# A change to a kernel

A Trainium2 kernel in Tile. Each change is traced through the code before it is run; then its result is given, and at the end why.

## The inputs

From the reference program:

~~~python
D_MODEL = 1024
BATCH = 1
SEQ = 128
DEPTH = 1
DEC_BATCH = 1
DEC_SEQ = 2048
PAST_LEN = 128
GRID_W = 64
W_BR = 512
N_BRANCH = 3
H_A = 4
DK = 128
DV = 128
CONV_K = 3
DELTA_CHUNK = 64
G_B = 4
CH_B = W_BR // G_B
CHUNK_B = 128
G_C = 4
CH_C = W_BR // G_C
N_IN = 3 * W_BR + 4 * H_A + 6 * W_BR + N_BRANCH * D_MODEL
EPS = 1e-6
kernel_name = 'hybrid_delta_sgu_fourier_flow_step'
_drawn_inputs = setup_inputs
def setup_inputs(seed: int = 0) -> dict:
    key = jax.random.key(seed)
    ks = jax.random.split(key, 24)
    nrm = lambda k, s: jax.random.normal(k, s, jnp.float32)
    dt = jnp.exp(jax.random.uniform(ks[8], (DEPTH, 2, H_A), jnp.float32) * (np.log(0.1) - np.log(0.001)) + np.log(0.001))
    return {
        'x_prompt': nrm(ks[0], (BATCH, SEQ, D_MODEL)),
        'x_sample': nrm(ks[1], (DEC_BATCH, DEC_SEQ, D_MODEL)),
        'state_delta': 0.5 * nrm(ks[2], (DEC_BATCH, DEPTH, 2, H_A, DK, DV)),
        'c': nrm(ks[3], (DEC_BATCH, D_MODEL)),
        'c_ctx': nrm(ks[4], (D_MODEL,)),
        'ln_g': 1.0 + 0.05 * nrm(ks[5], (DEPTH, D_MODEL)),
        'w_ada': 0.5 * D_MODEL ** -0.5 * nrm(ks[6], (DEPTH, D_MODEL, 3 * D_MODEL)),
        'b_ada': 0.02 * nrm(ks[7], (DEPTH, 3 * D_MODEL)),
        'w_in': D_MODEL ** -0.5 * nrm(ks[9], (DEPTH, D_MODEL, N_IN)),
        'conv_w': CONV_K ** -0.5 * nrm(ks[10], (DEPTH, CONV_K, 3 * W_BR)),
        'a_log': jnp.log(jax.random.uniform(ks[11], (DEPTH, 2, H_A), jnp.float32, 1.0, 16.0)),
        'dt_bias': dt + jnp.log(-jnp.expm1(-dt)),
        'o_norm_g': 1.0 + 0.05 * nrm(ks[12], (DEPTH, DV)),
        'sgu_norm_g': 1.0 + 0.05 * nrm(ks[13], (DEPTH, W_BR)),
        'w_spatial': CHUNK_B ** -0.5 * nrm(ks[14], (DEPTH, G_B, CHUNK_B, CHUNK_B)),
        'b_spatial': 1.0 + 0.02 * nrm(ks[15], (DEPTH, G_B, CHUNK_B)),
        'w_branch': W_BR ** -0.5 * nrm(ks[16], (DEPTH, N_BRANCH, W_BR, D_MODEL)),
        'w_out': D_MODEL ** -0.5 * nrm(ks[17], (DEPTH, D_MODEL, D_MODEL)),
        'final_g': 1.0 + 0.05 * nrm(ks[18], (D_MODEL,)),
    }
def setup_inputs(seed=0):
    import zlib
    import numpy as np
    out = dict(_drawn_inputs(seed))
    spreads = {}
    factors = {'state_delta': 4.312, 'o_norm_g': 8.0, 'sgu_norm_g': 8.0, 'b_spatial': 8.0}
    for name, (base, spread) in spreads.items():
        noise = np.random.default_rng([zlib.crc32(name.encode()), seed]).standard_normal(out[name].shape)
        drawn = base * np.exp(spread * noise) if base else spread * noise
        out[name] = __import__('jax').numpy.asarray(drawn.astype(out[name].dtype))
    for name, factor in factors.items():
        out[name] = (out[name] * factor).astype(out[name].dtype)
    return out
~~~

## The kernel

This version passes the check below. Parts that the changes do not touch are left out, as marked.

~~~python
import math
from contextlib import ExitStack
import numpy as np
import concourse.bass as bass
import concourse.tile as tile
from concourse import mybir
from concourse._compat import with_exitstack
F32 = mybir.dt.float32
F16 = mybir.dt.float16
I32 = mybir.dt.int32
BF16 = mybir.dt.bfloat16
AF = mybir.ActivationFunctionType
ALU = mybir.AluOpType
PSUM = bass.MemoryType.PSUM
DRAM = bass.MemoryType.DRAM
AX = mybir.AxisListType
P = 128
D = 1024
KT = 8
NS = 2048
NP = 128
NTOK = NS + NP
NCH = NTOK // P
H = 4
WB = 512
EPS = 1e-6
C_QKV, C_BD, C_ZA, C_U, C_V, C_ZB, C_XC, C_ZC, C_G = 0, 1536, 1552, 2064, 2576, 3088, 3600, 4112, 4624
QUOTA = 1.6
SCAN = 1.39
MT = 0.015
XB = 4
AD = (0, 2, 4, 6)
CQ = 545
FS = 4096.0
TBS = [(0, 512), (512, 512), (1024, 512), (1536, 512), (2048, 128)]
_CONSTS = [
# ... lines 37 to 41 left out
_COFF = {}
# ... lines 43 to 46 left out
_CW = _n
_CF = _COFF["dft2"][0]
# ... lines 49 to 84 left out
    def bd(ms):
        m = np.zeros((P, P))
        for n_, x in enumerate(ms):
            m[n_ * 32:(n_ + 1) * 32, n_ * 32:(n_ + 1) * 32] = x
        return m
# ... lines 90 to 98 left out
def hybrid_flow_kernel(ctx: ExitStack, tc: tile.TileContext, x_prompt, x_sample, state_delta, c, c_ctx, ln_g, w_ada,
# ... lines 100 to 102 left out
    V, A, G, PE, SY = nc.vector, nc.scalar, nc.gpsimd, nc.tensor, nc.sync
    uid, rot = [0], [0]
    def nm(s):
        uid[0] += 1
        return f"{s}_{uid[0]}"
    def pool(stack, name, bufs, **kw):
        return stack.enter_context(tc.tile_pool(name=name, bufs=bufs, **kw))
    def sb(pl, shape, tag, dt=F32, bufs=None):
        kw = {} if bufs is None else {"bufs": bufs}
        return pl.tile(list(shape), dt, tag=tag, name=nm(tag), **kw)
    cp = pool(ctx, "cp", 1)
    xnp = pool(ctx, "xnp", 1)
    wp = pool(ctx, "wp", 2)
# ... lines 116 to 121 left out
    def bank(pl, shape, tag="b"):
        if pl is ps_d:
            rot[0] += 1
            pl = ps_d[rot[0] % 3]
        return pl.tile(list(shape), F32, tag=tag, name=nm(tag))
    def dram(name, shape, dt=F32):
        return drp.tile(list(shape), dt, tag=name, name=name)
# ... lines 129 to 132 left out
    K = {n_: cst[:, a:b] for n_, (a, b) in _COFF.items() if b <= _CF}
# ... lines 134 to 138 left out
    def mm(out, l, r, start=True, stop=True):
        PE.matmul(out, l, r, start=start, stop=stop)
    def mm3(out, l, r):
        mm(out, l[0], r[0], True, False)
        mm(out, l[0], r[1], False, False)
        mm(out, l[1], r[0], False, True)
    def rsqrt(out, ss, mul, w):
        V.tensor_scalar(out, ss, mul, EPS, ALU.mult, ALU.add)
        G.tensor_tensor(out, out, mhalf.to_broadcast([P, w]), ALU.pow)
    def widened(ss, pl, tag):
        sb16 = sb(pl, [P, 1], tag + "b", BF16)
        V.tensor_copy(sb16, ss)
        return sb16
    def scales(ss, pl, tag, sb16=None):
        ps = bank(ps_x, [P, 1])
        mm(ps, ones16, widened(ss, pl, tag) if sb16 is None else sb16)
        t = sb(pl, [P, 4], tag)
        V.tensor_copy(t[:, 0:1], ps)
        h = t[:, 3:4].bitcast(I32)
        V.tensor_scalar(h, t[:, 0:1].bitcast(I32), 24, None, ALU.logical_shift_right)
        V.tensor_scalar(t[:, 1:2].bitcast(I32), h, -8388608.0, 204.0 * 8388608, ALU.mult, ALU.add)
        V.tensor_scalar(t[:, 2:3].bitcast(I32), h, 8388608.0, 50.0 * 8388608, ALU.mult, ALU.add)
        return t[:, 1:2], t[:, 2:3]
    def load_w(src, nkt, cols=P, hi=None, lo=None, tag="w", bufs=5):
        return convert(read_w(src, nkt, cols, tag), nkt, cols, hi, lo, tag, bufs)
    def read_w(src, nkt, cols=P, tag="w"):
        st = sb(wp, [P, nkt, cols], "wst" if cols == P else tag + "st", bufs=2 if cols == P else 1)
        SY.dma_start(st, src.rearrange("(k p) c -> p k c", p=P))
        return st
    def converting(w, st, nkt, cols=P, hi=None, lo=None, tag="w", bufs=5):
        wpool = bwp[0] if tag == "b" else wp
        if tag == "z":
# ... lines 171 to 174 left out
        w.hi = sb(wpool, [P, nkt, cols], tag + "hi", F16, bufs=bufs) if hi is None else hi
        w.lo = sb(wpool, [P, nkt, cols], tag + "lo", F16, bufs=bufs) if lo is None else lo
        ss = sb(wp, [P, 1], "wss", bufs=4)
        A.activation(w.lo, st, AF.Square, accum_out=ss)
# ... lines 179 to 187 left out
        w.inv = sb(wp, [P, 1], "winv", bufs=10)
        V.tensor_mul(w.inv, inv, isx)
        yield
        A.activation(w.hi, st, AF.Copy, scale=s)
        V.scalar_tensor_tensor(w.lo, st, s, w.hi, ALU.mult, ALU.subtract)
    def convert(st, nkt, *args, **kw):
        w = _W()
        for _ in converting(w, st, nkt, *args, **kw):
            pass
        return w
    xh = sb(xnp, [P, KT, NTOK], "xh", F16)
    xl = sb(xnp, [P, KT, NTOK], "xl", F16)
    def gemm_T(ps, w, c0, rh, rl, nkt=KT, start=True, stop=True):
        for k in range(nkt):
            mm(ps, w.hi[:, k, c0:c0 + P], rh[:, k, :], start and k == 0, False)
            mm(ps, w.hi[:, k, c0:c0 + P], rl[:, k, :], False, False)
            mm(ps, w.lo[:, k, c0:c0 + P], rh[:, k, :], False, stop and k == nkt - 1)
            if k % 2:
                pace.part(rh.shape[-1] / 400)
    def gemm_N(ps, lh, ll, w, c0, n, nkt=KT):
        for k in range(nkt):
            mm(ps, lh[:, k, :], w.hi[:, k, c0:c0 + n], k == 0, False)
            mm(ps, lh[:, k, :], w.lo[:, k, c0:c0 + n], False, False)
            mm(ps, ll[:, k, :], w.hi[:, k, c0:c0 + n], False, k == nkt - 1)
    w_in_, w_ada_, b_ada_ = w_in[0], w_ada[0], b_ada[0]
    xs_, xp_ = x_sample[0], x_prompt[0]
    def xrows(t0, n):
        return xs_[t0:t0 + n, :] if t0 < NS else xp_[t0 - NS:t0 - NS + n, :]
# ... lines 216 to 222 left out
        for db in range(KT):
# ... lines 224 to 228 left out
    def read_next():
        if len(wread) < min(len(wdone) - len(wsteps) + 2, len(wlist)):
            src, nkt, tag, bufs = wlist[len(wread)]
            wread.append(read_w(src, nkt))
    def begin():
        i = len(wdone)
        if i >= goal[0] or (wlist[i][2] == "b" and not bwp):
            return False
        if len(wread) == i:
            read_next()
        wdone.append(_W())
        wsteps.append(converting(wdone[i], wread[i], wlist[i][1], tag=wlist[i][2], bufs=wlist[i][3]))
        return True
    def weight_step():
        if wlate[0] > 0:
            wlate[0] -= 1
            if wlate[0] == 0:
                read_next()
        if wsteps or begin():
            if next(wsteps[0], 1):
                wsteps.pop(0)
                wlate[0] = 2
    def fetch(upto):
        goal[0] = max(goal[0], min(upto, len(wlist)))
    def getw(n=1, ahead=0):
        i = wnext[0]
        wnext[0] += n
        fetch(i + n)
        while len(wdone) - len(wsteps) < i + n:
            weight_step()
        fetch(i + n + ahead)
        r = wdone[i:i + n]
        return r[0] if n == 1 else r
    def ahead(n):
        fetch(wnext[0] + n)
    class Pace:
        def __init__(self):
            self.gen, self.acc, self.quota, self.fine, self.given = None, 0.0, 1.0, False, 0.0
        def start(self, gen, quota):
            self.gen, self.acc, self.quota = gen, 0.0, quota
        def part(self, us):
            if self.fine:
                self.given += us
                self.steps(us)
        def tick(self, us):
            weight_step()
            self.steps(us - self.given)
            self.given = 0.0
        def steps(self, us):
            self.acc += us
            while self.gen is not None and self.acc >= self.quota:
                self.acc -= self.quota
                if next(self.gen, 0) == 0:
                    self.gen = None
        def drain(self):
            while self.gen is not None:
                if next(self.gen, 0) == 0:
                    self.gen = None
# ... lines 287 to 298 left out
    NPRM = 65
    prm = sb(p0p, [NPRM, P], "prm", bufs=1)
    pc = sb(cp, [P, NPRM], "pc")
    def columns():
        SY.dma_start(prm[0:8, :], ln_g.rearrange("o (k p) -> (o k) p", p=P))
        SY.dma_start(prm[8:44, :], conv_w[0].rearrange("t (k p) -> (t k) p", p=P))
        SY.dma_start(prm[44:48, :], sgu_norm_g.rearrange("o (k p) -> (o k) p", p=P))
        SY.dma_start(prm[48:49, :], o_norm_g)
        SY.dma_start(prm[49:65, :], b_ada[0, 0:2 * D].rearrange("(k p) -> k p", p=P))
        pp = bank(ps_x, [P, NPRM])
        PE.transpose(pp, prm, ident[:NPRM, :NPRM])
        V.tensor_copy(pc, pp)
# ... lines 311 to 317 left out
    def ada_sum(acc, st, ks, fresh=True):
        for g in range(2):
            for i, k in enumerate(ks):
                if i == 0 and fresh:
                    V.tensor_scalar(acc[:, g, :], st[:, i, :], scT[:, k, g:g + 1], None, ALU.mult)
                else:
                    V.scalar_tensor_tensor(acc[:, g, :], st[:, i, :], scT[:, k, g:g + 1], acc[:, g, :], ALU.mult, ALU.add)
    pa = bank(ps_x, [P, 16, 2])
    xts = {}
    def load_x(t0, tn):
        xt = sb(p0p, [P, tn // P, D], "xt")
        SY.dma_start(xt, xrows(t0, tn).rearrange("(j p) d -> p j d", p=P))
        xts[t0] = xt
# ... lines 331 to 408 left out
    def h3(ap):
        return ap.rearrange("p (h x) -> p h x", h=H)
    LP = NTOK + 4
# ... lines 412 to 424 left out
    CN = _CW - _CF
    cf = sb(pool(cfs, "cfp", 1), [P, 2, CN], "cf", F16)
    def fourier_consts():
        for c0 in range(0, CN, WB):
            c1 = min(c0 + WB, CN)
            st = sb(ep, [P, c1 - c0], "st", bufs=3)
            SY.dma_start(st, consts[:, _CF + c0:_CF + c1])
            yield
            A.copy(cf[:, 0, c0:c1], st)
            V.tensor_tensor(cf[:, 1, c0:c1], st, cf[:, 0, c0:c1], ALU.subtract)
            yield
    v4s = ExitStack()
    v4p = pool(v4s, "v4p", 1)
    v4.extend(sb(v4p, [P, 4, KT, P], n_, F16) for n_ in ("v4hi", "v4lo"))
    a1 = ExitStack()
    a1p = pool(a1, "a1p", 2)
    def decays():
# ... lines 442 to 459 left out
        NH = 2 * NCH * H
# ... lines 461 to 466 left out
        al = sb(a1p, [P, 2, H], "al", bufs=1)
# ... lines 468 to 474 left out
        A.activation(e0, e0, AF.Exp, scale=-1.0)
# ... lines 476 to 490 left out
        HN = NH // 2
# ... lines 492 to 511 left out
        def rows_of(t):
            if t % 5 in (0, 1):
                row = sb(dq, [P, 2, WB], "dc", bufs=2)
            elif t % 5 == 2:
                row = sb(dx, [P, 1024], "E").rearrange("p (d x) -> p d x", d=2)
            else:
                if t % 5 == 3:
                    xb[0] = sb(dx, [P, 2048], "XB")
                row = xb[0][:, (t % 5 - 3) * 1024:(t % 5 - 2) * 1024].rearrange("p (d x) -> p d x", d=2)
            row = row.rearrange("p d (h i) -> p d h i", h=H)
            for d in range(2):
                SY.dma_start(row[:, d], gamR[d, t * H:(t + 1) * H, :].rearrange("h (o i) -> o h i", o=1).to_broadcast([P, H, P]))
            return row
        def flush(t, row):
            A.activation(row, row, AF.Exp)
            A.dma_start(decD[t], row.rearrange("p d h i -> p d (h i)"))
        xb = [None]
        ready = [rows_of(t) for t in range(3)]
        yield 1
        last = None
# ... lines 532 to 573 left out
    wsn = sb(ep, [P, WB], "st", bufs=3).rearrange("p (g q) -> p g q", g=4)
# ... lines 575 to 585 left out
    GROUPS = [[16], list(range(0, 4)), list(range(4, 8)), list(range(8, 12)), list(range(12, 16))]
# ... lines 587 to 589 left out
    def chunk_off(t):
        return t * P if t < 16 else NS + 2
    def bc(col, n):
        return col.rearrange("p (h o) -> p h o", o=1).to_broadcast([P, H, n])
    d2 = pool(dl, "dqc", 1, side="right")
    def rows(part, t):
        x = sb(d2, [P, H, P], "kq" if part else "qr", bufs=3 if part else 2)
        SY.dma_start(x, qkvD[part * 4:part * 4 + 4, :, chunk_off(t):chunk_off(t) + P].rearrange("h p t -> p h t"))
        return x
    owed = []
    def late(dst, src):
        if owed:
            SY.dma_start(*owed.pop())
        if dst is not None:
            owed.append((dst, src))
    def prep(g, ci, t, nxt, held):
# ... lines 606 to 608 left out
        def turned(part):
            ps = bank(ps_d, [P, WB])
            for h in range(H):
                PE.transpose(ps[:, hs(h)], cur[part][:, h, :], ident)
            return ps
        def norm(ps, i):
            sq = sb(dq, [P, WB], "sq")
            for h in range(H):
                A.activation(sq[:, hs(h)], ps[:, hs(h)], AF.Square, accum_out=ss[:, i, h:h + 1])
            V.tensor_scalar(ss[:, i, :], ss[:, i, :], EPS, None, ALU.add)
            G.tensor_tensor(ss[:, i, :], ss[:, i, :], mhalf.to_broadcast([P, H]), ALU.pow)
        def more(key, make):
            if nxt is not None:
                held[key] = make()
# ... lines 623 to 638 left out
        T = sb(d2, [P, 2, WB], "T", F16)
# ... lines 640 to 678 left out
    def decay_rows(t):
        dc = sb(dq, [P, 2, WB], "dc", bufs=2)
        SY.dma_start(dc, decD[t])
        return dc
    def base_inverse(g):
        nt = len(GROUPS[g])
        nb = 16 * nt
        XB = sb(dx, [P, 2048], "XB")
        X, tmp = XB[:, 0:1024], XB[:, 1024:2048]
        E = sb(dx, [P, 1024], "E")
# ... lines 689 to 694 left out
        for _ in range(8):
# ... lines 696 to 717 left out
    def zeroed(cols, tag):
        t = sb(dq, [P, cols], tag, F16)
        G.memset(t, 0.0)
        return t
    def level(d, t):
# ... lines 723 to 742 left out
        ES = Ef.rearrange("p (h b l w c) -> p h b l w c", h=H, b=4, l=2, w=2)
        wT, wR = 1 - d, d
        rows = lambda a, b: slice(64 * a + 32 * b, 64 * a + 32 * b + 32)
        first, second = slice(64 * a0, 64 * a0 + 64), slice(64 - 64 * a0, 128 - 64 * a0)
# ... lines 747 to 778 left out
        yield R16
        def negated(hi, lo, src):
            A.activation(hi, src, AF.Copy, scale=-1.0 / FS)
            V.scalar_tensor_tensor(lo, src, -1.0 / FS, hi, ALU.mult, ALU.subtract)
# ... lines 783 to 789 left out
        Q = q_hi[0]
# ... lines 791 to 794 left out
        A.activation(Qv[second, 0], ps[second], AF.Copy, scale=1.0 / FS)
# ... lines 796 to 804 left out
    def split(t_, src, scale=1.0):
        A.activation(t_[:, 0, :], src, AF.Copy, scale=scale)
        V.scalar_tensor_tensor(t_[:, 1, :], src, scale, t_[:, 0, :], ALU.mult, ALU.subtract)
# ... lines 808 to 829 left out
    def scan():
# ... lines 831 to 844 left out
        loaded = step_loads(0)
        lev = level(0, 16)
        R = next(lev)
        for _ in range(14):
# ... lines 849 to 857 left out
        for i_, (d, s_, t) in enumerate(order):
            if s_ == 0:
                S = S16 = None
# ... lines 861 to 932 left out
        for _ in att:
# ... lines 934 to 950 left out
        A.activation(of, o, AF.Square, accum_out=oss[0][:, t:t + 1])
# ... lines 952 to 977 left out
        for i_, (g, ci, t) in enumerate(seq):
# ... lines 979 to 999 left out
        for _ in scan():
# ... lines 1001 to 1005 left out
    def silu_unit(ti, w, by=None):
        t0, tn = TBS[ti]
        ps = bank(ps_mm, [P, tn])
        gemm_T(ps, w, 0, xh[:, :, t0:t0 + tn], xl[:, :, t0:t0 + tn])
        sg = sb(ep, [P, tn], "sg", bufs=4)
        with tc.high_priority():
            A.activation(sg, ps, AF.Sigmoid, scale=w.inv)
        with tc.high_priority():
            V.scalar_tensor_tensor(sg, ps, w.inv if by is None else by, sg, ALU.mult, ALU.mult)
        return sg
    def gate_unit(n, g, ti, w, src, sg=None, own=False):
        t0, tn = TBS[ti]
        if sg is None:
            own = True
            sg = silu_unit(ti, w)
        o = sb(ep, [P, tn], "st", bufs=3)
        G.tensor_tensor(o, sg, src, ALU.mult)
        A.activation(sg, o, AF.Square, accum_out=oss[n][:, g * 5 + ti:g * 5 + ti + 1])
        G.dma_start(obD[n][g, :, t0:t0 + tn], o)
        pace.tick(tn / 100 if own else 0.2)
# ... lines 1026 to 1039 left out
    def spatial(t, vn):
        vs = sb(bp, [P, 4, P], "vs", bufs=4)
        ps = bank(ps_x, [P, 4, P])
        for g in range(4):
            mm(ps[:, g, :], vn[:, g, :], wsT[:, g, :])
        for g in range(4):
            V.scalar_tensor_tensor(vs[:, g, :], ps[:, g, :], sgug(g), bsp[:, g, :], ALU.mult, ALU.add)
        vout.append((t, vs))
    def vstore():
        t, vs = vout.pop(0)
        SY.dma_start(vsD[:, :, t * P:(t + 1) * P].rearrange("g p t -> p g t"), vs)
# ... lines 1051 to 1053 left out
        ts = slice(t * P, (t + 1) * P)
# ... lines 1055 to 1061 left out
        sq = sb(ep, [P, WB], "st", bufs=3)
# ... lines 1063 to 1110 left out
    XS, YS, PS_ = 2.0 ** -15, 2.0 ** -3, 2.0 ** -4
    for g in range(4):
        xw, zw = getw(2, 2)
        for gh in range(1):
# ... lines 1115 to 1119 left out
            def columns_of(q, xc):
                if q < 16:
                    ps = bank(ps_x, [P, 4, 64, 2])
                    for i in range(4):
                        mm3(ps[:, i].rearrange("p a b -> p (a b)"), [xc[:, l, i, :] for l in range(2)], K["dft2"])
                    hi, lo = [Y1[:, l, :, 2 * q:2 * q + 8].rearrange("p k (t r) -> p t k r", r=2) for l in range(2)]
                    A.copy(hi, ps)
                    V.tensor_tensor(lo, ps, hi, ALU.subtract)
                    return None
                ps = bank(ps_x, [P, 2 * P])
                mm3(ps, [xc[:, l, 0, :] for l in range(2)], K["dftcs"])
                yp = sb(fp, [P, 2, 4, P], "xc", F16, bufs=2)[:, :, 0:2].rearrange("p l a b -> p l (a b)")
                A.activation(yp[:, 0], ps, AF.Copy, scale=PS_)
                V.scalar_tensor_tensor(yp[:, 1], ps, PS_, yp[:, 0], ALU.mult, ALU.subtract)
                return yp
            prev = None
            for q in range(0, NCH, 4):
                qn = min(4, NCH - q)
                ps = bank(ps_mm, [P, qn, P])
                for i in range(qn):
# ... lines 1140 to 1142 left out
                xc = sb(fp, [P, 2, qn, P], "xc", F16, bufs=2)
                with tc.high_priority():
                    A.activation(xc[:, 0], ps, AF.Copy, scale=XS)
                    V.scalar_tensor_tensor(xc[:, 1], ps, XS, xc[:, 0], ALU.mult, ALU.subtract)
                if prev is not None:
                    columns_of(*prev)
                prev = (q, xc)
                pace.tick(1.5 * qn)
            yv = yT[:, 0:NS].rearrange("p (r k) -> p k r", k=64)
            def rows_in(q4):
                ps = bank(ps_x, [P, 4, P])
                for qq in range(4):
                    pl = q4 * 4 + qq
                    mm3(ps[:, qq, :], [Y1[:, l, pl * 4:pl * 4 + 4, :].rearrange("p a r -> p (a r)") for l in range(2)], K["dfth"])
                X2 = X2s[q4 % 2]
                for part, d_, s_ in ((0, slice(0, 65), slice(0, 65)), (1, slice(1, 64), slice(65, P))):
                    A.copy(X2[:, 0, :, part, d_], ps[:, :, s_])
                    V.tensor_tensor(X2[:, 1, :, part, d_], ps[:, :, s_], X2[:, 0, :, part, d_], ALU.subtract)
                V.tensor_copy(X2[:, :, :, 0, 127:64:-1], X2[:, :, :, 0, 1:64])
                V.tensor_scalar(X2[:, :, :, 1, 127:64:-1], X2[:, :, :, 1, 1:64], -1.0, None, ALU.mult)
                return X2
            def rows_out(q4, X2):
                pu = bank(ps_mm, [P, 4, P])
                for qq in range(4):
                    ca, cb = ("rc", "rms") if qq < 2 else (("rxa", "rxb") if (q4, qq) == (0, 2) else ("rms", "rmc"))
                    for i_, c_ in enumerate((ca, cb)):
                        x_, k_ = [X2[:, l, qq, i_, :] for l in range(2)], K[c_]
                        mm(pu[:, qq, :], x_[0], k_[0], i_ == 0, False)
                        mm(pu[:, qq, :], x_[0], k_[1], False, False)
                        mm(pu[:, qq, :], x_[1], k_[0], False, i_ == 1)
                us = sb(fp, [P, 8, 32], "us", bufs=2)
                A.copy(us.rearrange("p k r -> p (k r)"), pu[:, 2:4].rearrange("p a r -> p (a r)"))
                uc = pu[:, 0:2].rearrange("p a (k r) -> p (a k) r", r=32)
                k0, k1 = max(1, 8 * q4), 8 * q4 + 8
                n0 = k0 - 8 * q4
                V.tensor_tensor(yv[:, k0:k1, :], uc[:, n0:8, :], us[:, n0:8, :], ALU.add)
                V.tensor_tensor(yv[:, 64 - k0:64 - k1:-1, :], uc[:, n0:8, :], us[:, n0:8, :], ALU.subtract)
                if n0:
                    A.copy(yv[:, 0, :], uc[:, 0, :])
                    A.copy(yv[:, 32, :], us[:, 0, :])
            yp = columns_of(*prev)
            fronts, held = [], None
            for q4 in range(5):
                if q4 < 3:
                    fronts.append(silu_unit(q4, zw, zc))
                    pace.tick(4.0)
                nx = rows_in(q4) if q4 < 4 else None
                if held is not None:
                    rows_out(q4 - 1, held)
                    pace.tick(2.5)
                held = nx
                if q4 == 2:
                    ps = bank(ps_x, [P, P])
                    for i_, kc in enumerate(([k_[:, 0:P] for k_ in K["dftcs"]], K["dftms"])):
                        y_ = [yp[:, l, i_ * P:(i_ + 1) * P] for l in range(2)]
                        mm(ps, kc[0], y_[0], i_ == 0, False)
                        mm(ps, kc[0], y_[1], False, False)
                        mm(ps, kc[1], y_[0], False, i_ == 1)
                    A.activation(yT[:, NS:NTOK], ps, AF.Copy, scale=YS / PS_)
            for ti, (t0, tn) in enumerate(TBS):
                gate_unit(2, g, ti, zw, yT[:, t0:t0 + tn], fronts[ti] if ti < 3 else silu_unit(ti, zw, zc), ti > 2)
    fs.close()
# ... lines 1205 to 1207 left out
    HALVES = [(0, 1024, TBS[0:2]), (1024, 1152, TBS[2:])]
    ms_ = ExitStack()
    bwp.append(pool(ms_, "bwp", 1))
    big = pool(ms_, "big", 1)
    o16 = sb(big, [P, 2, 4, NTOK], "big", F16)
    def branch_scale(n, cols):
        ss = sb(ep, [P, 1], "bss2")
        V.tensor_reduce(ss, oss[n][:, 0:cols], AX.X, ALU.add)
        return scales(ss, ep, "bsc")
    def branch_block(n, s, t0, tn):
        for g in range(4):
            st = sb(ep, [P, tn], "st", bufs=3)
            SY.dma_start(st, obD[n][g, :, t0:t0 + tn])
            yield
            A.activation(o16[:, 0, g, t0:t0 + tn], st, AF.Copy, scale=s)
            V.scalar_tensor_tensor(o16[:, 1, g, t0:t0 + tn], st, s, o16[:, 0, g, t0:t0 + tn], ALU.mult, ALU.subtract)
    def merge(n, first, inv, each=None, halves=HALVES, mid=None, then=None):
        steps, sinv = iter(()), None
        for db in range(KT):
            gw, bw = getw(2, 2)
            binv = sb(ep, [P, 2], "binv")
            V.tensor_mul(binv[:, 0:1], inv, bw.inv)
            V.tensor_mul(binv[:, 1:2], binv[:, 0:1], sx)
            if each is not None:
                each(db)
            if db == KT - 1 and then is not None:
                s_, sinv = branch_scale(*then)
            for h0, hn, tbs in halves:
                mrow = sb(big, [P, hn], "mrow", bufs=2)
                if not first:
                    SY.dma_start(mrow, mD[db][:, h0:h0 + hn])
                if each is not None and (n == 0 or db > 3):
                    next(gates, 0)
                for t0, tn in tbs:
                    if first and db == 0:
                        for tb in TBS[0:2] if t0 == 0 else TBS[TBS.index((t0, tn)) + 1:][:1]:
                            for _ in branch_block(n, s1_, *tb):
                                pass
                    ps = bank(ps_mm, [P, tn])
                    gemm_T(ps, gw, 0, xh[:, :, t0:t0 + tn], xl[:, :, t0:t0 + tn])
                    sg = sb(ep, [P, tn], "sg", bufs=4)
                    with tc.high_priority():
                        A.activation(sg, ps, AF.Sigmoid, scale=gw.inv)
                    ps = bank(ps_mm, [P, tn])
                    gemm_T(ps, bw, 0, o16[:, 0, :, t0:t0 + tn], o16[:, 1, :, t0:t0 + tn], nkt=4)
                    mr = mrow[:, t0 - h0:t0 - h0 + tn]
                    if first:
                        with tc.high_priority():
                            V.scalar_tensor_tensor(mr, ps, binv[:, 1:2], sg, ALU.mult, ALU.mult)
                    else:
                        with tc.high_priority():
                            V.scalar_tensor_tensor(sg, ps, binv[:, 1:2], sg, ALU.mult, ALU.mult)
                        G.tensor_tensor(mr, mr, sg, ALU.add)
                    pace.tick(tn * MT)
                    if sinv is not None:
                        for _ in steps:
                            pass
                        steps = branch_block(then[0], s_, t0, tn)
                        next(steps, 0)
                (SY if first else G).dma_start(mD[db][:, h0:h0 + hn], mrow)
                if mid is not None and db == KT - 1:
                    mid(h0)
        for _ in steps:
            pass
        return sinv
    gateD = dram("gate", [2, D])
    def gate_rows():
        for blk in range(4):
            cs = slice(2 * D + blk * 256, 2 * D + (blk + 1) * 256)
            acc = sb(ep, [P, 512], "sg", bufs=4).rearrange("p (g c) -> p g c", g=2)
            for k0 in range(0, KT, 4):
                st = sb(wp, [P, 4, 256], "wst", bufs=2)
                SY.dma_start(st, w_ada_[k0 * P:(k0 + 4) * P, cs].rearrange("(k p) c -> p k c", p=P))
                yield 1
                ada_sum(acc, st, range(k0, k0 + 4), k0 == 0)
                yield 1
            gr = sb(ep, [P, 512], "st", bufs=3)[0:2, 0:256]
# ... lines 1285 to 1290 left out
    gates = gate_rows()
    s1_, inv_ = branch_scale(1, 20)
    inv_ = merge(1, True, inv_, then=(2, 20))
    def finish_delta(db):
        if db == KT - 1:
            pace.drain()
    inv_ = merge(2, False, inv_, finish_delta, then=(0, 17))
    cs_.close()
    orp = pool(ctx, "orp", 1, side="right")
    whi = sb(orp, [P, KT, D], "wohi", F16)
    wlo = sb(orp, [P, KT, D], "wolo", F16)
    wos = sb(orp, [P, KT + 1], "wos")
    twD = dram("tw", [P, 4, 4, 1024], F16)
    wsc = []
    def out_squares(i):
        st = read_w(w_out[0][:, i * P:(i + 1) * P], KT)
        A.activation(sb(orp, [P, KT, P], "t16", F16, bufs=2), st, AF.Square, accum_out=wos[:, i:i + 1])
    def out_pair(j):
        if not wsc:
            V.tensor_reduce(wos[:, KT:KT + 1], wos[:, 0:KT], AX.X, ALU.add)
            wsc.extend(scales(wos[:, KT:KT + 1], orp, "osc"))
        s = wsc[0]
        left, right = [read_w(w_out[0][:, i * P:(i + 1) * P], KT) for i in (j, j + 4)]
        for i, st in ((j, left), (j + 4, right)):
            hi, lo = [w_[:, :, i * P:(i + 1) * P] for w_ in (whi, wlo)]
            A.activation(hi, st, AF.Copy, scale=s)
            V.scalar_tensor_tensor(lo, st, s, hi, ALU.mult, ALU.subtract)
        b11, b21, b12, b22 = left[:, 0:4], left[:, 4:8], right[:, 0:4], right[:, 4:8]
        tf = sb(orp, [P, 4, P], "tf")
        for n, (x_, y_, op_) in enumerate(((b12, b11, ALU.subtract), (b22, b12, ALU.subtract), (tf, b11, ALU.add),
                                           (b21, tf, ALU.subtract))):
            G.tensor_tensor(tf, x_, y_, op_)
            t16 = sb(orp, [P, 2, 4, P], "t16", F16, bufs=2)
            A.activation(t16[:, 0], tf, AF.Copy, scale=s)
            V.scalar_tensor_tensor(t16[:, 1], tf, s, t16[:, 0], ALU.mult, ALU.subtract)
            SY.dma_start(twD[:, n, j], t16.rearrange("p l k c -> p (l k c)"))
    def m_load(t, pl, tag):
        mt = sb(pl, [P, KT, P], tag, bufs=3 if tag == "mt" else 2)
        SY.dma_start(mt, mD[:, :, t * P:(t + 1) * P].rearrange("k p t -> p k t"))
        return mt
    def m_scale(mts):
        jk = sb(orp, [P, KT, P], "t16", F16, bufs=2)
        ss = sb(orp, [P, 3], "mss", bufs=2)
        for i, mt in enumerate(mts):
            A.activation(jk, mt, AF.Square, accum_out=ss[:, i:i + 1])
        if len(mts) > 1:
            V.tensor_add(ss[:, 2:3], ss[:, 0:1], ss[:, 1:2])
        s, inv = scales(ss[:, 2:3] if len(mts) > 1 else ss[:, 0:1], orp, "msc")
        minv = sb(orp, [P, 1], "minv", bufs=3)
        V.tensor_mul(minv, inv, wsc[1])
        return s, minv
    def halved(hi, lo, src, s):
        A.activation(hi, src, AF.Copy, scale=s)
        V.scalar_tensor_tensor(lo, src, s, hi, ALU.mult, ALU.subtract)
    def out_single(t):
        mt = m_load(t, big, "mrow")
        mh, ml = [sb(orp, [P, KT, P], n_, F16) for n_ in ("mh", "ml")]
        with tc.high_priority():
            s, minv = m_scale([mt])
            halved(mh, ml, mt, s)
        return mh, ml, minv
    def pair_sums(ts, pl, tag):
        a, b = [m_load(t, pl, tag) for t in ts]
        s, minv = m_scale([a, b])
        sf = sb(orp, [P, 4, 4, P], "sf")
        a11, a12, a21, a22 = a[:, 0:4], a[:, 4:8], b[:, 0:4], b[:, 4:8]
        G.tensor_tensor(sf[:, 0], a21, a22, ALU.add)
        G.tensor_tensor(sf[:, 1], sf[:, 0], a11, ALU.subtract)
        G.tensor_tensor(sf[:, 2], a11, a21, ALU.subtract)
        G.tensor_tensor(sf[:, 3], a12, sf[:, 1], ALU.subtract)
        return a, b, sf, s, minv
    def pair_operands(i, a, b, sf, s, minv):
        v = xl.rearrange("p k t -> p (k t)")[:, (i % 2) * 7168:(i % 2 + 1) * 7168].rearrange("p (l s k c) -> p l s k c", l=2, s=7, k=4)
        with tc.high_priority():
            halved(v[:, 0, 0:2].rearrange("p s k c -> p (s k) c"), v[:, 1, 0:2].rearrange("p s k c -> p (s k) c"), a, s)
            halved(v[:, 0, 2], v[:, 1, 2], b[:, 4:8], s)
            halved(v[:, 0, 3:7], v[:, 1, 3:7], sf, s)
        return v, minv
    gp, pre = [], []
    def half_gate(i):
        t = sb(ep, [P, 512], "st", bufs=3)
        SY.dma_start(t, gateD[1:2, i * 512:(i + 1) * 512].to_broadcast([P, 512]))
        gp.append(t)
    PAIRS = [(t, t + 1) for t in list(range(8, 16, 2)) + list(range(0, 8, 2))]
    def ahead_out(h0):
        if h0:
            pre.append(out_single(16))
            pre.append(pair_sums(PAIRS[0], wp, "wst"))
            for i in range(2):
                half_gate(i)
    def tail(db):
        if db < 3:
            for i in range(3 * db, min(3 * db + 3, KT)):
                out_squares(i)
        elif db < 7:
            out_pair(db - 3)
        if db == KT - 1:
            for _ in gates:
                pass
    merge(0, False, inv_, tail, HALVES[::-1], ahead_out)
    ms_.close()
    tw = xh.rearrange("p k t -> p (k t)")[:, 0:16384].rearrange("p (n j l k c) -> p n j l k c", n=4, j=4, l=2, k=4)
    for n in (2, 0, 1, 3):
        SY.dma_start(tw[:, n].rearrange("p j l k c -> p j (l k c)"), twD[:, n])
    nxt = pair_operands(0, *pre[1])
    op = pool(ctx, "op", 2)
    def rows_of(t):
        hh = sb(op, [P, D], "hh", bufs=5)
        SY.dma_start(hh, xrows(t * P, P))
        return hh
    h16 = rows_of(16)
    gb = sb(op, [P, D], "gb", bufs=1)
    SY.dma_start(gb, gateD[0:1, :].to_broadcast([P, D]))
    fg = sb(op, [P, D], "fg", bufs=1)
    SY.dma_start(fg, final_g[None, :].to_broadcast([P, D]))
    jk = sb(op, [P, D], "ojk", F16, bufs=1)
    def final(hh, t, sq=None):
        ss2 = sb(op, [P, 1], "hss")
        if sq is None:
            A.activation(jk, hh, AF.Square, accum_out=ss2)
        else:
            V.tensor_add(ss2, sq[:, 0:1], sq[:, 1:2])
        rsqrt(ss2, ss2, 1.0 / D, 1)
        for cs in ([slice(0, D)] if sq is None else [slice(0, 512), slice(512, D)]):
            V.scalar_tensor_tensor(hh[:, cs], hh[:, cs], ss2, fg[:, cs], ALU.mult, ALU.mult)
            SY.dma_start(y_sample[0, t * P:(t + 1) * P, cs] if t < 16 else y_prompt[0, :, cs], hh[:, cs])
    mh, ml, minv = pre[0]
    wo = _W()
    wo.hi, wo.lo = whi, wlo
    for i in range(2):
        cs = slice(i * 512, (i + 1) * 512)
        ps = bank(ps_mm, [P, 512])
        gemm_N(ps, mh, ml, wo, i * 512, 512)
        with tc.high_priority():
            V.scalar_tensor_tensor(gp[i], ps, minv, gp[i], ALU.mult, ALU.mult)
        G.tensor_tensor(h16[:, cs], gp[i], h16[:, cs], ALU.add)
    final(h16, 16)
    def raw(kk, cc):
        return lambda l, k: (whi, wlo)[l][:, 4 * kk + k, 512 * cc:512 * cc + 512]
    def mixed(n):
        return lambda l, k: tw[:, n, :, l, k, :]
    L, R = slice(0, 512), slice(512, D)
    for i_, (ta, tb) in enumerate(PAIRS):
        end = i_ == len(PAIRS) - 1
        v, minv = nxt
        ha, hb = rows_of(ta), rows_of(tb)
        part = sb(op, [P, 2], "part")
        def gated(dst, src, cs):
            with tc.high_priority():
                V.scalar_tensor_tensor(dst, src, minv, gb[:, cs], ALU.mult, ALU.mult)
        def added(hh, src, cs, last=False):
            (V if last else G).tensor_tensor(hh[:, cs], src, hh[:, cs], ALU.add)
        def temp():
            return sb(ep, [P, 512], "sg", bufs=4)
        def formed(slot, w, even):
            ps = bank(ps_mm if even else ps_d, [P, 512])
            for k in range(4):
                mm(ps, v[:, 0, slot, k, :], w(0, k), k == 0, False)
                mm(ps, v[:, 0, slot, k, :], w(1, k), False, False)
                mm(ps, v[:, 1, slot, k, :], w(0, k), False, k == 3)
            return ps
        def kept(ps):
            t = temp()
            with tc.high_priority():
                A.copy(t, ps)
            return t
        def joined(dst, ps, other):
            with tc.high_priority():
                V.tensor_tensor(dst, ps, other, ALU.add)
            return dst
        u1 = kept(formed(0, raw(0, 0), True))
        u2 = joined(temp(), formed(4, mixed(2), False), u1)
        c11 = joined(u1, formed(1, raw(1, 0), True), u1)
        gated(c11, c11, L)
        added(ha, c11, L)
        u5 = kept(formed(3, mixed(0), False))
        u3 = joined(temp(), formed(5, mixed(1), True), u2)
        G.tensor_tensor(u2, u2, u5, ALU.add)
# ... lines 1469 to 1473 left out
        added(ha, c12, R)
        final(ha, ta)
        c21 = joined(u3, formed(2, mixed(3), True), u3)
        gated(c21, c21, L)
        added(hb, c21, L, end)
        if end:
            A.activation(jk[:, R], hb[:, R], AF.Square, accum_out=part[:, 1:2])
            A.activation(jk[:, L], hb[:, L], AF.Square, accum_out=part[:, 0:1])
        final(hb, tb, part if end else None)
        if not end:
            nxt = pair_operands(i_ + 1, *pair_sums(PAIRS[i_ + 1], op, "mt"))
_INS = ['x_prompt', 'x_sample', 'state_delta', 'c', 'c_ctx', 'ln_g', 'w_ada', 'b_ada', 'w_in', 'conv_w', 'a_log',
        'dt_bias', 'o_norm_g', 'sgu_norm_g', 'w_spatial', 'b_spatial', 'w_branch', 'w_out', 'final_g']
_OUTS = [((1, NP, D), 'float32'), ((1, NS, D), 'float32'), ((1, 1, 2, H, P, P), 'float32')]
def kernel(**inputs):
    import numpy as _np
    import concourse.bacc as _bacc
    import concourse.tile as _tile
    from concourse import mybir as _mybir
    from concourse.bass_utils import run_bass_kernel_spmd as _run
    nc = _bacc.Bacc("TRN2", target_bir_lowering=False, num_devices=1)
    arrays, args = {}, []
    for name in _INS + ["consts"]:
        a = _const_array() if name == "consts" else _np.ascontiguousarray(inputs[name])
        arrays[f"in_{name}_dram"] = a
        args.append(nc.dram_tensor(f"in_{name}_dram", a.shape, _mybir.dt.from_np(a.dtype), kind="ExternalInput").ap())
    for i, (shape, dtype) in enumerate(_OUTS):
        dt = _mybir.dt.from_np(_np.dtype(dtype))
        args.append(nc.dram_tensor(f"out_{i}_dram", shape, dt, kind="ExternalOutput").ap())
    with _tile.TileContext(nc, schedule_with_timeline_sim=True) as tc:
        hybrid_flow_kernel(tc, *args)
    r = _run(nc, [arrays], core_ids=[0])
    return tuple(r.results[0][f"out_{i}_dram"] for i in range(len(_OUTS)))
~~~

## The check

Each version is built for the chip and then run in the instruction-level simulator with its race detector on. The run must end, and the outputs must be finite and agree with the reference within bounds. A version can fail by a data race, a semaphore race, a deadlock, NaN or inf, wrong values, a read of memory that it has not written, or a refusal by the build. The simulator fills memory that was never written with NaN and refuses most reads of bytes that still belong to an earlier tile. Tile gives a tile its slot at its first write; tiles of one tag take their slots in the order in which the code first writes them, while other ready work may be reordered; a deadlock over slots is found when the kernel is built. The race detector takes semaphore waits and drains, with what follows from them, as order. Queue order serves between TensorE's matmuls and transposes, except in the row-tile case below; on another engine it does not order a compute instruction's write after an earlier compute instruction's read, whatever the distance. It also counts as data races, when nothing orders them, two engines on one PSUM bank and 32-partition quadrant, reads included; two matmuls from different row tiles of one tiling mode into one bank and quadrant; and two Pool instructions in which different Q7 cores both read or both write the same 16 partitions, the cores being counted from each operand's start partition. A wait on an engine's compute instruction covers its earlier compute instructions. Most reads of SBUF or PSUM bytes last written under another tensor's name are refused, padding included.

## Change 1, to the kernel above

~~~diff
--- before.py
+++ after.py
@@ -1221,7 +1221,7 @@
             yield
             A.activation(o16[:, 0, g, t0:t0 + tn], st, AF.Copy, scale=s)
             V.scalar_tensor_tensor(o16[:, 1, g, t0:t0 + tn], st, s, o16[:, 0, g, t0:t0 + tn], ALU.mult, ALU.subtract)
-    def merge(n, first, inv, each=None, halves=HALVES, mid=None, then=None):
+    def merge(n, first, inv, each=None, halves=HALVES, mid=None, then=None, work=iter(())):
         steps, sinv = iter(()), None
         for db in range(KT):
             gw, bw = getw(2, 2)
@@ -1259,6 +1259,7 @@
                             V.scalar_tensor_tensor(sg, ps, binv[:, 1:2], sg, ALU.mult, ALU.mult)
                         G.tensor_tensor(mr, mr, sg, ALU.add)
                     pace.tick(tn * MT)
+                    next(work, 0)
                     if sinv is not None:
                         for _ in steps:
                             pass
@@ -1302,30 +1303,61 @@
     wos = sb(orp, [P, KT + 1], "wos")
     twD = dram("tw", [P, 4, 4, 1024], F16)
     wsc = []
-    def out_squares(i):
-        st = read_w(w_out[0][:, i * P:(i + 1) * P], KT)
-        A.activation(sb(orp, [P, KT, P], "t16", F16, bufs=2), st, AF.Square, accum_out=wos[:, i:i + 1])
-    def out_pair(j):
-        if not wsc:
-            V.tensor_reduce(wos[:, KT:KT + 1], wos[:, 0:KT], AX.X, ALU.add)
-            wsc.extend(scales(wos[:, KT:KT + 1], orp, "osc"))
+    def block(i):
+        return read_w(w_out[0][:, i * P:(i + 1) * P], KT)
+    def out_weights():
+        kept = tc.keep_in_program_order
+        st = None
+        for i in range(KT + 1):
+            last, st = st, block(i) if i < KT else None
+            if last is not None:
+                kept(A.activation(sb(orp, [P, KT, P], "t16", F16, bufs=2), last, AF.Square, accum_out=wos[:, i - 1:i]))
+            yield
+        kept(V.tensor_reduce(wos[:, KT:KT + 1], wos[:, 0:KT], AX.X, ALU.add))
+        wsc.extend(scales(wos[:, KT:KT + 1], orp, "osc"))
         s = wsc[0]
-        left, right = [read_w(w_out[0][:, i * P:(i + 1) * P], KT) for i in (j, j + 4)]
-        for i, st in ((j, left), (j + 4, right)):
-            hi, lo = [w_[:, :, i * P:(i + 1) * P] for w_ in (whi, wlo)]
-            A.activation(hi, st, AF.Copy, scale=s)
-            V.scalar_tensor_tensor(lo, st, s, hi, ALU.mult, ALU.subtract)
-        b11, b21, b12, b22 = left[:, 0:4], left[:, 4:8], right[:, 0:4], right[:, 4:8]
-        tf = sb(orp, [P, 4, P], "tf")
-        for n, (x_, y_, op_) in enumerate(((b12, b11, ALU.subtract), (b22, b12, ALU.subtract), (tf, b11, ALU.add),
-                                           (b21, tf, ALU.subtract))):
-            G.tensor_tensor(tf, x_, y_, op_)
-            t16 = sb(orp, [P, 2, 4, P], "t16", F16, bufs=2)
-            A.activation(t16[:, 0], tf, AF.Copy, scale=s)
-            V.scalar_tensor_tensor(t16[:, 1], tf, s, t16[:, 0], ALU.mult, ALU.subtract)
-            SY.dma_start(twD[:, n, j], t16.rearrange("p l k c -> p (l k c)"))
+        order_, ready = [0, 4, 1, 5, 2, 6, 3, 7, None, None], []
+        b_, st = None, None
+        for i in range(10):
+            prev, last, b_, st = b_, st, order_[i], block(order_[i]) if order_[i] is not None else None
+            if last is not None:
+                hi, lo = [w_[:, :, prev * P:(prev + 1) * P] for w_ in (whi, wlo)]
+                kept(A.activation(hi, last, AF.Copy, scale=s))
+                kept(V.scalar_tensor_tensor(lo, last, s, hi, ALU.mult, ALU.subtract))
+                if prev > 3:
+                    ready.extend((n, prev - 4) for n in range(4))
+            for _ in range(2):
+                if ready:
+                    quarter_sum(*ready.pop(0))
+                yield
+        while ready:
+            quarter_sum(*ready.pop(0))
+            yield
+    tf_ = []
+    def quarter_sum(n, j):
+        kept = tc.keep_in_program_order
+        quarter = lambda kk, cc: [w_[:, 4 * kk:4 * kk + 4, (4 * cc + j) * P:(4 * cc + j + 1) * P] for w_ in (whi, wlo)]
+        b11, b12, b21, b22 = [quarter(kk, cc) for kk in range(2) for cc in range(2)]
+        if not tf_:
+            tf_.append(sb(orp, [P, 4, P], "tf"))
+        tf = tf_[0]
+        if n < 2:
+            (ah, al), (bh, bl) = (b12, b11) if n == 0 else (b22, b12)
+            kept(V.tensor_tensor(tf, ah, bh, ALU.subtract))
+            kept(V.tensor_tensor(tf, tf, al, ALU.add))
+            kept(V.tensor_tensor(tf, tf, bl, ALU.subtract))
+        elif n == 2:
+            for x_ in b11:
+                kept(V.tensor_tensor(tf, tf, x_, ALU.add))
+        else:
+            kept(V.tensor_tensor(tf, b21[0], tf, ALU.subtract))
+            kept(V.tensor_tensor(tf, tf, b21[1], ALU.add))
+        t16 = sb(orp, [P, 2, 4, P], "t16", F16, bufs=2)
+        kept(A.copy(t16[:, 0], tf))
+        kept(V.tensor_tensor(t16[:, 1], tf, t16[:, 0], ALU.subtract))
+        SY.dma_start(twD[:, n, j], t16.rearrange("p l k c -> p (l k c)"))
     def m_load(t, pl, tag):
-        mt = sb(pl, [P, KT, P], tag, bufs=3 if tag == "mt" else 2)
+        mt = sb(pl, [P, KT, P], tag, bufs=4 if tag == "mt" else 2)
         SY.dma_start(mt, mD[:, :, t * P:(t + 1) * P].rearrange("k p t -> p k t"))
         return mt
     def m_scale(mts):
@@ -1349,23 +1381,30 @@
             s, minv = m_scale([mt])
             halved(mh, ml, mt, s)
         return mh, ml, minv
-    def pair_sums(ts, pl, tag):
-        a, b = [m_load(t, pl, tag) for t in ts]
+    def pair_sums(a, b):
         s, minv = m_scale([a, b])
+        yield
         sf = sb(orp, [P, 4, 4, P], "sf")
         a11, a12, a21, a22 = a[:, 0:4], a[:, 4:8], b[:, 0:4], b[:, 4:8]
         G.tensor_tensor(sf[:, 0], a21, a22, ALU.add)
         G.tensor_tensor(sf[:, 1], sf[:, 0], a11, ALU.subtract)
         G.tensor_tensor(sf[:, 2], a11, a21, ALU.subtract)
         G.tensor_tensor(sf[:, 3], a12, sf[:, 1], ALU.subtract)
-        return a, b, sf, s, minv
+        summed.append((a, b, sf, s, minv))
     def pair_operands(i, a, b, sf, s, minv):
         v = xl.rearrange("p k t -> p (k t)")[:, (i % 2) * 7168:(i % 2 + 1) * 7168].rearrange("p (l s k c) -> p l s k c", l=2, s=7, k=4)
-        with tc.high_priority():
-            halved(v[:, 0, 0:2].rearrange("p s k c -> p (s k) c"), v[:, 1, 0:2].rearrange("p s k c -> p (s k) c"), a, s)
-            halved(v[:, 0, 2], v[:, 1, 2], b[:, 4:8], s)
-            halved(v[:, 0, 3:7], v[:, 1, 3:7], sf, s)
-        return v, minv
+        operands.append((v, minv))
+        halved(v[:, 0, 0:2].rearrange("p s k c -> p (s k) c"), v[:, 1, 0:2].rearrange("p s k c -> p (s k) c"), a, s)
+        yield
+        halved(v[:, 0, 2], v[:, 1, 2], b[:, 4:8], s)
+        yield
+        for h in (slice(0, 2), slice(2, 4)):
+            halved(v[:, 0, 3:7][:, h], v[:, 1, 3:7][:, h], sf[:, h], s)
+            yield
+    def run(gen):
+        for _ in gen:
+            pass
+    summed, operands = [], []
     gp, pre = [], []
     def half_gate(i):
         t = sb(ep, [P, 512], "st", bufs=3)
@@ -1375,24 +1414,20 @@
     def ahead_out(h0):
         if h0:
             pre.append(out_single(16))
-            pre.append(pair_sums(PAIRS[0], wp, "wst"))
+            run(pair_sums(*[m_load(t, wp, "wst") for t in PAIRS[0]]))
             for i in range(2):
                 half_gate(i)
     def tail(db):
-        if db < 3:
-            for i in range(3 * db, min(3 * db + 3, KT)):
-                out_squares(i)
-        elif db < 7:
-            out_pair(db - 3)
         if db == KT - 1:
             for _ in gates:
                 pass
-    merge(0, False, inv_, tail, HALVES[::-1], ahead_out)
+    merge(0, False, inv_, tail, HALVES[::-1], ahead_out, work=out_weights())
     ms_.close()
     tw = xh.rearrange("p k t -> p (k t)")[:, 0:16384].rearrange("p (n j l k c) -> p n j l k c", n=4, j=4, l=2, k=4)
     for n in (2, 0, 1, 3):
         SY.dma_start(tw[:, n].rearrange("p j l k c -> p j (l k c)"), twD[:, n])
-    nxt = pair_operands(0, *pre[1])
+    with tc.high_priority():
+        run(pair_operands(0, *summed[0]))
     op = pool(ctx, "op", 2)
     def rows_of(t):
         hh = sb(op, [P, D], "hh", bufs=5)
@@ -1414,6 +1449,7 @@
         for cs in ([slice(0, D)] if sq is None else [slice(0, 512), slice(512, D)]):
             V.scalar_tensor_tensor(hh[:, cs], hh[:, cs], ss2, fg[:, cs], ALU.mult, ALU.mult)
             SY.dma_start(y_sample[0, t * P:(t + 1) * P, cs] if t < 16 else y_prompt[0, :, cs], hh[:, cs])
+    loaded = [m_load(t, op, "mt") for t in PAIRS[1]]
     mh, ml, minv = pre[0]
     wo = _W()
     wo.hi, wo.lo = whi, wlo
@@ -1425,6 +1461,7 @@
             V.scalar_tensor_tensor(gp[i], ps, minv, gp[i], ALU.mult, ALU.mult)
         G.tensor_tensor(h16[:, cs], gp[i], h16[:, cs], ALU.add)
     final(h16, 16)
+    run(pair_sums(*loaded))
     def raw(kk, cc):
         return lambda l, k: (whi, wlo)[l][:, 4 * kk + k, 512 * cc:512 * cc + 512]
     def mixed(n):
@@ -1432,7 +1469,15 @@
     L, R = slice(0, 512), slice(512, D)
     for i_, (ta, tb) in enumerate(PAIRS):
         end = i_ == len(PAIRS) - 1
-        v, minv = nxt
+        v, minv = operands[i_]
+        def coming():
+            if i_ + 2 < len(PAIRS):
+                nx = [m_load(t, op, "mt") for t in PAIRS[i_ + 2]]
+            if not end:
+                yield from pair_operands(i_ + 1, *summed[i_ + 1])
+            if i_ + 2 < len(PAIRS):
+                yield from pair_sums(*nx)
+        ahead_ = coming()
         ha, hb = rows_of(ta), rows_of(tb)
         part = sb(op, [P, 2], "part")
         def gated(dst, src, cs):
@@ -1448,6 +1493,7 @@
                 mm(ps, v[:, 0, slot, k, :], w(0, k), k == 0, False)
                 mm(ps, v[:, 0, slot, k, :], w(1, k), False, False)
                 mm(ps, v[:, 1, slot, k, :], w(0, k), False, k == 3)
+            next(ahead_, 0)
             return ps
         def kept(ps):
             t = temp()
@@ -1480,8 +1526,7 @@
             A.activation(jk[:, R], hb[:, R], AF.Square, accum_out=part[:, 1:2])
             A.activation(jk[:, L], hb[:, L], AF.Square, accum_out=part[:, 0:1])
         final(hb, tb, part if end else None)
-        if not end:
-            nxt = pair_operands(i_ + 1, *pair_sums(PAIRS[i_ + 1], op, "mt"))
+        run(ahead_)
 _INS = ['x_prompt', 'x_sample', 'state_delta', 'c', 'c_ctx', 'ln_g', 'w_ada', 'b_ada', 'w_in', 'conv_w', 'a_log',
         'dt_bias', 'o_norm_g', 'sgu_norm_g', 'w_spatial', 'b_spatial', 'w_branch', 'w_out', 'final_g']
 _OUTS = [((1, NP, D), 'float32'), ((1, NS, D), 'float32'), ((1, 1, 2, H, P, P), 'float32')]
~~~

### Trace

1. Hunks in order.
- `merge` gains `work=iter(())` and calls `next(work, 0)` after each `pace.tick`.
- `out_squares` and `out_pair` go. `block`, `out_weights` and `quarter_sum` come, touching tags `wst` (2 slots), `t16` (2), `tf` (1), `osc`, tiles `wos`, `whi`, `wlo`, and DRAM `twD`.
- Tag `mt` goes from 3 to 4 slots.
- `pair_sums` and `pair_operands` become generators filling `summed` and `operands`; tags `sf`, `msc`, `minv`, and the `xl` views.
- `ahead_out` and `tail` are trimmed; `merge(0, ...)` receives `out_weights()`.
- The tail loads `PAIRS[1]` early, runs its sums, and steps `coming()` from `formed`.

2. Does `out_weights` finish inside the merge? The first loop yields 9 times, i = 0..8. The second yields 2 × 10 = 20. Quarter sums become ready at i = 2, 4, 6, 8 (prev = 4, 5, 6, 7), four each, and two go per trip: trips 2-3, 4-5, 6-7, 8-9 take all 16, so the final `while` is empty. That makes 29 yields and 30 calls to end. `merge` calls `next(work, 0)` for 5 blocks × 8 db = 40. It ends at the last block of db 5, before `ahead_out` at db 7, so `wsc[1]` exists when `m_scale` reads it. The default `iter(())` in the other merges stays exhausted and harmless.

3. Are the sums fed by written bytes? At i = 0 of the first loop nothing is squared; at i = 1 block 0 goes to `wos[:, 0:1]`; at i = 8 block 7 goes to `wos[:, 7:8]`. The reduce reads 0:8, all written. In the second loop, i = 1 splits column block 0 and i = 2 block 4; only then do `(n, 0)` entries enter `ready`. At i = 8 block 7 is split, and block 3 was split at i = 7. Every `quarter` therefore reads columns j and j + 4 after both `whi` and `wlo` were written in those columns.

4. Is the algebra unchanged? The list comprehension gives (0,0), (0,1), (1,0), (1,1), bound to b11, b12, b21, b22. Before, `left[:, 0:4]` was b11, `left[:, 4:8]` b21, `right[:, 0:4]` b12: the same. n = 0 yields b12 − b11; n = 1 yields b22 − b12; n = 2 adds both halves of b11 to that; n = 3 forms b21h − tf + b21l. All four match the removed tuples, now already scaled by `s` through hi + lo, so `A.copy` without a scale is right. The hi/lo pair carries roughly twice the fp16 mantissa, and `t16` is split again from fp32 `tf`. No numerical fault is visible.

5. `tf` is now one tile reused across j. The order n = 0..3 within a j is kept by `ready.pop(0)`, so n = 2 and n = 3 find the earlier value. The next V write after `A.copy(t16[:, 0], tf)` is a WAR that Tile orders with its own semaphores. Operands are SBUF fp16/fp32 on V, legal, all from partition 0, hence no different-quadrant inputs.

6. Can `wst` with 2 slots deadlock? A block is now held across one or two `next(work)` calls, while weight reads and `gate_rows` use the same tag. Take block 0 read after the first tick, with two weights read ahead. Block 0 waits until a weight is converted. A conversion needs `whi`/`wlo` slots, freed by matmuls on weights already loaded; it needs nothing of block 0. Block 0 then frees its slot by its Square, which needs only `t16`, freed by an earlier Square or `twD` store. `block(i)` is requested just before the previous block is consumed, but that consumption reads `last` and does not need the new block.

7. `tc.keep_in_program_order` could add an edge. If it orders the marked instructions among themselves, the chain follows the order in which blocks are first written, so no cycle arises. If it also pinned them against the unmarked conversions on ScalarE, a pending weight holding a slot could sit behind a block's Square. Its definition and part of the body of `converting` are not printed; the Trainium skill does not say. This stays a residual risk, not a finding.

8. The last `wst` use is `m_load(t, wp, "wst")` at db 7. `tail(7)` has drained `gates` by then and `out_weights` is over. Both slots stay with `a` and `b` until `pair_operands(0, *summed[0])`. The last `getw` has taken its weights before that half, so no later conversion in this merge is waiting on a slot.

9. Do the single-slot tags survive the pipelining? `sf` and `msc` have one slot. Order: sums 0, operands 0, sums 1 (before the loop), then trip 0: operands 1, sums 2; trip 1: operands 2, sums 3; trip 2: operands 3; trip 3: nothing. Each `sf` and `s` is last read by its operands before the next sums write. `yield from` enforces that order, and `run(ahead_)` finishes it.

10. `mt` with 4 slots: `loaded` takes 2; trip 0 loads pair 2 into the other 2 before operands 1 reads pair 1; trip 1 loads pair 3 into pair 1's freed slots. `minv` with 3: at trip 0 pairs 0, 1, 2 are live, the tile for row block 16 being finished; exactly three. `operands[i_]` exists on each trip since `operands.append` runs in the preceding one. `coming` reads `i_` only within its own trip.

11. `xl` views: halves of 7168 elements, 14336 in all, against 8 × 2176 = 17408. Trip 0 writes half 1 while matmuls read half 0; trip 1 writes half 0 after trip 0's matmuls, ordered by Tile's WAR. Slices `[:, h]` cover `sf` 0:2 and 2:4, thus all four sums. `formed` reads every slot 0..6 from written bytes.

12. Space: `mt` grows by 4096 bytes. `op` opens after `ms_.close()` has released `big` (34816 + 9216 bytes per partition) and `bwp`. The new large `op` tiles come to 20480 + 4096 + 4096 + 2048 + 16384 = 47104. The `bwp` count is not printed, so the total cannot be formed; several buffers of 2 KiB per hi/lo pair would cover the rest.

13. Forecast: no certain fault appears. The riskiest new access is the block held in `wst` across weight and gate reads, closed by `A.activation(..., last, AF.Square, ...)` depending on nothing queued behind it. The residual risk is a slot deadlock through the ordering call, then space. A pass is expected.

Verdict before the run: it passes the check (chance of passing: 70 in 100).

### Result

The version passed the check.

## Why change 1 passed

A near version produced NaN or inf:

~~~text
NonfiniteError: tw_23216 has 131072 nan elements, 25%
~~~

From that version to this one:

~~~diff
--- before.py
+++ after.py
@@ -1314,5 +1314,4 @@
                 kept(A.activation(sb(orp, [P, KT, P], "t16", F16, bufs=2), last, AF.Square, accum_out=wos[:, i - 1:i]))
             yield
-            yield
         kept(V.tensor_reduce(wos[:, KT:KT + 1], wos[:, 0:KT], AX.X, ALU.add))
         wsc.extend(scales(wos[:, KT:KT + 1], orp, "osc"))
@@ -1328,5 +1327,4 @@
                 if prev > 3:
                     ready.extend((n, prev - 4) for n in range(4))
-            yield
             for _ in range(2):
                 if ready:
~~~

The easiest break is the budget of steps. `merge` calls `next(work, 0)` once per token block, 5 blocks × 8 `db` = 40 times, and nothing afterwards drains `out_weights()`. Here the generator yields 9 + 20 = 29 times, so call 30 finishes it, at the end of `db` 5. All 16 `twD[:, n, j]` stores are therefore traced before the `tw` loads.

The near version had two yields per trip of the first loop and three per trip of the second: 18 + 30 = 48. Call 40 stops at the extra `yield` of trip i = 7, after 10 sums: all of j = 0 and 1, and n = 0, 1 of j = 2. Six blocks are never stored, nor is column block 7 of `whi`/`wlo` ever written.

The message fits. A load `twD[:, n]` covers 128 × 4 × 1024 = 524288 elements; 131072 NaN is one missing j, 25%. That is likely the load of n = 0 or n = 1, since n = 2 and n = 3 lack two j each, 50%; the message names no n. The deciding rule is from the code: a generator without a final drain does only as much as its calls pay for. The NaN for unwritten memory is the simulator's fill.

On a chip. No chip run of this version is shown, and a pass in the simulator leaves that open.

The trace in hindsight. The forecast was right. Step 2 decided it: 29 yields, 30 calls needed, 40 available, finishing at the last block of `db` 5; the recount agrees. Step 3 adds that each sum is queued only after its columns are split. Step 9 ends its list too soon: `PAIRS` holds 8 pairs, not 4, so trip 2 also runs sums 4, trip 3 runs operands 4 and sums 5, and only trip 7 steps nothing; each operands call still comes before the next sums, so its conclusion stands. Step 7 rested on the unseen `tc.keep_in_program_order` and the part of `converting` that is not printed, and step 12 on an unprinted total; the pass settles that this build found neither a slot deadlock nor a lack of space.

To carry over. When straight-line work becomes a generator advanced from another loop, count its yields against the loop's `next` calls, and if no drain follows, check that the last store is reached before its reader.
